# A change to a kernel

A Trainium2 kernel in Tile. Each change is traced through the code before it is run; then its result is given, and at the end why.

## The inputs

From the reference program:

~~~python
D_MODEL = 1024
BATCH = 1
SEQ = 128
DEPTH = 2
DEC_BATCH = 1
DEC_SEQ = 256
PAST_LEN = 128
GRID_W = 64
N_HEADS = 8
QK_NOPE = 64
QK_ROPE = 32
V_HEAD = 64
Q_LORA = 384
KV_LORA = 256
AXIS_ROPE = QK_ROPE // 2
ROPE_THETA = 10000.0
Q_BLOCK = 128
W_CONF = D_MODEL // 4
CONF_K = 31
W_SC = D_MODEL // 4
SC_K = 3
W_FN = D_MODEL // 4
FN_GROUPS = 4
FN_GROUP_W = W_FN // FN_GROUPS
N_BRANCH = 4
FF_HIDDEN = ((8 * D_MODEL // 3 + 255) // 256) * 256
EPS = 1e-6
OFF_QA = 0
OFF_KVA = OFF_QA + Q_LORA
OFF_CONF = OFF_KVA + KV_LORA + QK_ROPE
OFF_SC = OFF_CONF + 2 * W_CONF
OFF_FN = OFF_SC + 3 * W_SC
OFF_GATE = OFF_FN + W_FN
IN_COLS = OFF_GATE + N_BRANCH * D_MODEL
kernel_name = 'hybrid_mla_conv_fourier_diffusion_step'
_drawn_inputs = setup_inputs
def setup_inputs(seed: int = 0) -> dict:
    key = jax.random.key(seed)
    ks = iter(jax.random.split(key, 40))
    def nrm(shape, scale):
        return jax.random.normal(next(ks), shape, jnp.float32) * scale
    def gain(shape):
        return 1.0 + nrm(shape, 0.02)
    d = D_MODEL
    return {
        'x_prompt': nrm((BATCH, SEQ, d), 1.0),
        'x_sample': nrm((DEC_BATCH, DEC_SEQ, d), 1.0),
        'cache_ckv': nrm((DEC_BATCH, DEPTH, PAST_LEN, KV_LORA), 1.0),
        'cache_krope': nrm((DEC_BATCH, DEPTH, PAST_LEN, QK_ROPE), 1.0),
        'c': nrm((DEC_BATCH, d), 1.0),
        'c_ctx': nrm((d,), 1.0),
        'w_ada': nrm((DEPTH, d, 6 * d), 0.5 * d ** -0.5),
        'b_ada': nrm((DEPTH, 6 * d), 0.01),
        'g_norm1': gain((DEPTH, d)),
        'g_norm2': gain((DEPTH, d)),
        'w_in': nrm((DEPTH, d, IN_COLS), d ** -0.5),
        'g_qa': gain((DEPTH, Q_LORA)),
        'w_qb': nrm((DEPTH, Q_LORA, N_HEADS * (QK_NOPE + QK_ROPE)), Q_LORA ** -0.5),
        'g_kva': gain((DEPTH, KV_LORA)),
        'w_kvb': nrm((DEPTH, KV_LORA, N_HEADS * (QK_NOPE + V_HEAD)), KV_LORA ** -0.5),
        'w_o_mla': nrm((DEPTH, N_HEADS * V_HEAD, d), (N_HEADS * V_HEAD) ** -0.5),
        'w_conf_dw': nrm((DEPTH, CONF_K, W_CONF), CONF_K ** -0.5),
        'b_conf_dw': nrm((DEPTH, W_CONF), 0.01),
        'g_conf_ln': gain((DEPTH, W_CONF)),
        'b_conf_ln': nrm((DEPTH, W_CONF), 0.01),
        'w_conf_pw': nrm((DEPTH, W_CONF, d), W_CONF ** -0.5),
        'w_sc_conv': nrm((DEPTH, SC_K, W_SC), SC_K ** -0.5),
        'w_sc_out': nrm((DEPTH, W_SC, d), W_SC ** -0.5),
        'w_fn': nrm((DEPTH, W_FN, d), W_FN ** -0.5),
        'w_out': nrm((DEPTH, d, d), d ** -0.5),
        'w_ffn_gate': nrm((DEPTH, d, FF_HIDDEN), d ** -0.5),
        'w_ffn_up': nrm((DEPTH, d, FF_HIDDEN), d ** -0.5),
        'w_ffn_down': nrm((DEPTH, FF_HIDDEN, d), FF_HIDDEN ** -0.5),
        'g_final': gain((d,)),
    }
def setup_inputs(seed=0):
    import zlib
    import numpy as np
    out = dict(_drawn_inputs(seed))
    spreads = {}
    factors = {'cache_ckv': 5.12,
     'cache_krope': 8.0,
     'b_ada': 3.076,
     'g_norm1': 2.845,
     'g_norm2': 6.742,
     'g_qa': 8.0,
     'g_kva': 7.691,
     'b_conf_dw': 23.988,
     'g_conf_ln': 53.297,
     'b_conf_ln': 182.823,
     'g_final': 20.052}
    for name, (base, spread) in spreads.items():
        noise = np.random.default_rng([zlib.crc32(name.encode()), seed]).standard_normal(out[name].shape)
        drawn = base * np.exp(spread * noise) if base else spread * noise
        out[name] = __import__('jax').numpy.asarray(drawn.astype(out[name].dtype))
    for name, factor in factors.items():
        out[name] = (out[name] * factor).astype(out[name].dtype)
    return out
~~~

## The kernel

This version passes the check below. Parts that the changes do not touch are left out, as marked.

~~~python
from collections import deque
from contextlib import ExitStack
import numpy as np
import concourse.bass as bass
import concourse.tile as tile
from concourse import mybir
from concourse._compat import with_exitstack
from concourse.masks import make_identity
F32 = mybir.dt.float32
F32R = mybir.dt.float32r
AF = mybir.ActivationFunctionType
ALU = mybir.AluOpType
AX = mybir.AxisListType
D = 1024
DEPTH = 2
TP = 128
TS = 256
TT = TP + TS
NH = 8
FF = 2816
EPS = 1e-6
THIRDS = ((0, 7), (7, 14), (14, 22))
ADA_GAP = 2
PE_MODS = ((0, 2), (0, 4), (0, 3), (0, 5), (1, 5))
ROW_MODS = ((1, 1), (1, 0), (1, 2), (1, 4), (1, 3))
ROW_RATE = 0.78
FIRST_PREP = (((0, 1), (1, 0), (1, 1)), ((0, 2), (1, 2), (1, 3), (1, 4)), ((0, 3), (1, 5), (1, 6), (1, 7)),
              ((0, 4), (0, 5)), ((0, 6),), ((0, 7),))
N_RAW = 7
N_SPLIT = 3
AHEAD = 2
GATE_BUDGET = 1.8
BRANCHES = ((3, "w_fn", 2, 1), (2, "w_sc_out", 2, 0), (0, "w_o_mla", 4, 5), (1, "w_conf_pw", 2, 3))
N_R = 30
N_F = 24
PP = slice(0, TP)
SS = slice(TP, TT)
def _rope_perm():
    d = np.arange(32)
    return np.where(d % 16 < 8, d + 8, d - 8)
def _first_cols():
    raw = 640 + np.arange(32)
    tiles = [t * 128 + np.arange(128) for t in range(5)]
    return tiles + [np.concatenate([raw, raw, raw, raw[_rope_perm()]])]
def _layer_blocks(l):
    ar = np.arange(128)
    out = []
    def win(c0):
        return c0 + ar
    def tile8(tag, w, cols):
        for k in range(8):
            out.append((tag, w, l, k, cols))
    def k_outer(tag, tiles):
        for k in range(6):
            for w, cols in tiles:
                out.append((tag, w, l, k, cols))
        for w, cols in tiles:
            for k in (6, 7):
                out.append((tag, w, l, k, cols))
# ... lines 60 to 64 left out
    for t in range(2):
        tile8("fn", "w_in", win(1952 + t * 128))
    for h in range(NH):
        rope = h * 96 + 64 + np.arange(32)
# ... lines 69 to 89 left out
    for a, b in THIRDS:
        for t in range(max(a, 3), b):
            tile8("gu", "w_ffn_gate", win(t * 128))
            tile8("gu", "w_ffn_up", win(t * 128))
        for o in range(8):
            for k in range(a, b):
                out.append(("dn", "w_ffn_down", l, k, win(o * 128)))
    return out
def _plan():
    items = [("a", 0, 1, k) for k in range(8)]
    first = deque(("a", 0, 0, k) for k in range(8))
    bias = deque(("b", k) for k in range(8))
    ada = deque(("a", l, p, k) for l, p in PE_MODS for k in range(8))
    rows = deque(("d", l, p, t) for l, p in ROW_MODS for t in range(8))
    n_rows = len(rows)
    n = 0
    for l in range(DEPTH):
        blocks = _layer_blocks(l)
        n_m = sum(b[0] in ("gu", "dn") for b in blocks) // 8 + 6
        n0 = len(blocks) // 8 - n_m
        for i in range(0, len(blocks), 8):
            items.append(("m", blocks[i:i + 8]))
            n += 1
            j = i // 8 - n0 - 5
            if n <= 5:
                items += [first.popleft() for _ in range((0, 0, 1, 2, 2, 3)[n])]
            elif bias:
                items += [bias.popleft(), bias.popleft()]
            elif l == 0 and j > 0:
                while rows and n_rows - len(rows) < j * ROW_RATE:
                    items.append(rows.popleft())
            elif n % ADA_GAP == 0 and ada:
                items.append(ada.popleft())
    assert not ada and not rows
    return items
class _Slots:
    def __init__(self, pool, n, shape, dt, name):
        self.free = deque(pool.tile(shape, dt, name=f"{name}{i}") for i in range(n))
    def get(self):
        return self.free.popleft()
    def put(self, *ts):
        self.free.extend(ts)
class _Stream:
    def __init__(self, nc, ws, plan, raw_p, split_p, on_ada, before_chunk, mid_chunk):
        self.nc, self.ws, self.items = nc, ws, plan
        self.raw_p, self.split_p = raw_p, split_p
        self.on_ada, self.before_chunk, self.mid_chunk = on_ada, before_chunk, mid_chunk
        self.mains = [i for i, it in enumerate(plan) if it[0] == "m"]
        self.pos = 0
        self.m = 0
        self.n_split = 0
        self.n_dma = 0
        self.raw = {}
        self.halves = {}
        self.cur = None
        self.b = 8
        self.extra = {}
        self.issued = {}
        self.mid_done = True
    def _first_unread(self):
        i = self.pos
        limit = self.mains[self.n_split] if self.n_split < len(self.mains) else len(self.items)
        while i < len(self.items) and self.items[i][0] == "m" and i < limit:
            i += 1
        return i
    def load(self):
        top = min(self._first_unread() + N_RAW, len(self.items))
        while self.n_dma < top:
            i = self.n_dma
            n = 768 if self.items[i][0] == "b" else 1024
            t = self.raw_p.tile([128, 1024], F32, name="raw")
            self.nc.sync.dma_start(out=t[:, 0:n], in_=self.ws[i][:, 0:n])
            self.raw[i] = t
            self.issued[i] = self.m
            self.n_dma += 1
            if i in self.extra:
                self.extra.pop(i)()
    def _hi(self):
        i = self.mains[self.n_split]
        self.load()
        r = self.raw[i]
        hi = self.split_p.tile([128, 1024], F32R, name="whi")
        self.nc.scalar.copy(hi, r)
        self.halves[i] = [hi]
    def _split(self):
        i = self.mains[self.n_split]
        if i not in self.halves:
            self._hi()
        hi, r = self.halves[i][0], self.raw.pop(i)
        lo = self.split_p.tile([128, 1024], F32R, name="wlo")
        self.nc.vector.tensor_tensor(out=lo, in0=r, in1=hi.bitcast(F32), op=ALU.subtract)
        self.halves[i].append(lo)
        self.n_split += 1
    def hi_first(self):
        self._hi()
    def lo_first(self):
        self._split()
    def used(self):
        if self.b >= 4 and not self.mid_done:
            self.mid_done = True
            self.mid_chunk()
        if self.b < 8 or self.m < 4 or self.n_split == len(self.mains):
            return
        i = self.mains[self.n_split]
        self.load()
        if i in self.raw and self.issued[i] < self.m - 1 and i not in self.halves and self.n_split < self.m + AHEAD + 1:
            self._hi()
    def adas(self):
        while self.pos < len(self.items) and self.items[self.pos][0] != "m":
            self.load()
            self.on_ada(self.items[self.pos], self.raw.pop(self.pos))
            self.pos += 1
    def chunk(self):
        if not self.mid_done:
            self.mid_chunk()
        self.mid_done = False
        self.adas()
        self.before_chunk()
        while self.n_split < min(self.m + min(AHEAD, self.m) + 1, len(self.mains)):
            self.load()
            i = self.mains[self.n_split]
            if i not in self.raw or (self.n_split > self.m + 1 and i not in self.halves and self.issued[i] == self.m):
                break
            self._split()
        self.load()
        self.cur = self.halves.pop(self.pos)
        self.blocks = self.items[self.pos][1]
        self.pos += 1
        self.m += 1
        self.b = 0
    def block(self, tag, width=1):
        if self.b == 8:
            self.chunk()
        b = self.b
        assert self.blocks[b][0] == tag, (self.blocks[b][:4], tag)
        self.b += width
        return tuple(t[:, b * 128:(b + width) * 128] for t in self.cur)
class _Tasks:
    def __init__(self):
        self.q = deque()
        self.turn = 0
        self.last = 0
    def add(self, fn, cost=1.0, delay=1, name=None):
        self.q.append((fn, cost, delay, name))
    def first(self, fn, cost=1.0):
        self.q.appendleft((fn, cost, 0, None))
    def run(self, budget):
        self.turn += 1
        fresh = True
        while self.q and self.turn >= self.last + self.q[0][2] and (fresh or self.q[0][1] <= budget):
            fn, cost, _, _ = self.q.popleft()
            fn()
            budget -= cost
            fresh = False
            self.last = self.turn
        return budget
    def until(self, name):
        while any(t[3] == name for t in self.q):
            self.q.popleft()[0]()
        self.last = self.turn
@with_exitstack
def kernel_body(ctx: ExitStack, tc: tile.TileContext, ws, xin, vec, cv, cc, kr, tab_d, dft_d,
# ... lines 252 to 255 left out
    const = ctx.enter_context(tc.tile_pool(name="const", bufs=1))
    raw_p = ctx.enter_context(tc.tile_pool(name="raw_p", bufs=N_RAW))
    split_p = ctx.enter_context(tc.tile_pool(name="split_p", bufs=N_SPLIT))
    act_p = ctx.enter_context(tc.tile_pool(name="act_p", bufs=1))
    soft_p = ctx.enter_context(tc.tile_pool(name="soft_p", bufs=2))
    small = ctx.enter_context(tc.tile_pool(name="small", bufs=8))
    tr_p = ctx.enter_context(tc.tile_pool(name="tr_p", bufs=1))
    rt_p = ctx.enter_context(tc.tile_pool(name="rt_p", bufs=1))
    ps_acc = ctx.enter_context(tc.tile_pool(name="ps_acc", bufs=3, space=bass.MemoryType.PSUM))
    ps_s = ctx.enter_context(tc.tile_pool(name="ps_s", bufs=2, space=bass.MemoryType.PSUM))
    ps_t = ctx.enter_context(tc.tile_pool(name="ps_t", bufs=2, space=bass.MemoryType.PSUM))
    ps_a = ctx.enter_context(tc.tile_pool(name="ps_a", bufs=1, space=bass.MemoryType.PSUM))
    F = _Slots(act_p, N_F, [128, 400], F32, "f")
    R = _Slots(act_p, N_R, [128, 386], F32R, "r")
    x = const.tile([128, 8, TT], F32, name="x")
    vecs = const.tile([128, vec.shape[1]], F32, name="vecs")
    tab = const.tile([128, TS], F32, name="tab")
    dft = const.tile([128, 1536], F32, name="dft")
    ident = const.tile([128, 128], F32, name="ident")
    ones = {n: const.tile([128, 128], F32, name=f"ones{n}") for n in (1024, 384, 256)}
    eps = const.tile([128, 1], F32, name="eps")
    silu_c = const.tile([128, 8, 32], F32, name="silu_c")
    c_tmp = const.tile([128, 2, 8, 2], F32, name="c_tmp")
    mod = const.tile([128, DEPTH, 6, 8, 2], F32, name="mod")
    bias0 = const.tile([128, 6, 2], F32, name="bias0")
    gqa_s = const.tile([128, DEPTH, 3], F32, name="gqa_s")
    dw_h = const.tile([128, DEPTH, 2, 31], F32, name="dw_h")
    ln_h = const.tile([128, 2, DEPTH, 2], F32, name="ln_h")
    kT = const.tile([128, NH, 512], F32, name="kT")
    v_sb = const.tile([128, 4, 512], F32, name="v_sb")
    c_row = kT[:, 0:4, :].rearrange("p a b -> p (a b)")
    junk = v_sb.rearrange("p a b -> p (a b)")
    cpad = [const.tile([128, 429], F32, name=f"cpad{i}") for i in range(2)]
    spad = [const.tile([128, 387], F32, name=f"spad{i}") for i in range(2)]
    def vv(name, *shape):
        o, n = V0[name]
        a = vecs[:, o:o + n]
        if len(shape) == 2:
            return a.rearrange("p (a b) -> p a b", a=shape[0])
        if len(shape) == 3:
            return a.rearrange("p (a b c) -> p a b c", a=shape[0], b=shape[1])
        return a
    b_ada = vv("b_ada", DEPTH, 6, 8)
    g_norm = {1: vv("g_norm1", DEPTH, 8), 2: vv("g_norm2", DEPTH, 8)}
    g_qa = vv("g_qa", DEPTH, 3)
    g_kva = vv("g_kva", DEPTH, 2)
# ... lines 302 to 307 left out
    c_in = vv("c", 8, 2)
    dve, act, pe, pool = nc.vector, nc.scalar, nc.tensor, nc.gpsimd
    AT = slice(0, TT)
    HALVES = ((PP, 0), (SS, 1))
    def mm(out, lhsT, rhs, start=True, stop=True):
        pe.matmul(out, lhsT=lhsT, rhs=rhs, start=start, stop=stop)
    def mm3(out, w, m, start, stop, n=AT):
        mm(out, w[0], m[0][:, n], start, False)
        mm(out, w[0], m[1][:, n], False, False)
        mm(out, w[1], m[0][:, n], False, stop)
    def tt(out, a, b, op):
        dve.tensor_tensor(out=out, in0=a, in1=b, op=op)
    def ts(out, a, s, op):
        dve.tensor_scalar(out=out, in0=a, scalar1=s, scalar2=None, op0=op)
    def stt(out, a, s, b, op0, op1):
        dve.scalar_tensor_tensor(out=out, in0=a, scalar=s, in1=b, op0=op0, op1=op1)
    def actf(out, a, func, **k):
        act.activation(out=out, in_=a, func=func, **k)
    def tables(name):
        act.preload_act_table_set(name)
    def new_acc():
        return ps_acc.tile([128, 512], F32, name="acc")
    def new_s():
        return ps_s.tile([128, 512], F32, name="sps")
    def new_t():
        return ps_t.tile([128, 512], F32, name="tps")
    def sub_hi(src, hi, lo, n=AT):
        tt(lo[:, n], src, hi[:, n].bitcast(F32), ALU.subtract)
    def split(src, n=AT):
        hi, lo = R.get(), R.get()
        act.copy(hi[:, n], src)
        sub_hi(src, hi, lo, n)
        return hi, lo
    held = []
    def hold(*fns):
        old, held[:] = list(held), fns
        for fn in old:
            fn()
    def split_hi(src, n=AT):
        hi, lo = R.get(), R.get()
        act.copy(hi[:, n], src)
        return (hi, lo), lambda: sub_hi(src, hi, lo, n)
    urgent, tasks, slow = _Tasks(), _Tasks(), _Tasks()
    budget = [2.0]
    attn_at, attn_slot = {}, [0]
    ada_ps = [None]
    sh_pad = [None]
    def on_ada(item, raw):
        k = item[-1]
        if item[0] == "d":
            on_row(item, raw)
            return
        if k == 0:
            ada_ps[0] = ps_a.tile([128, 512], F32, name="adaps")
        ps = ada_ps[0]
        n = 192 if item[0] == "b" else 256
        lhsT = sh_pad[0][:, 32 * k:32 * k + 32] if item[0] == "b" else silu_c[:, k, :]
        for j in range(4):
            mm(ps[32 * j:32 * j + 32, 0:n], lhsT, raw[:, n * j:n * j + n], k == 0, k == 7)
        if k == 7:
            if item[0] == "b":
                F.put(sh_pad[0])
            urgent.add(lambda: ada_end(item, ps), 0.5, 0)
    def c_rows():
        nc.sync.dma_start(out=c_row, in_=cv[:, :].rearrange("r d -> (r d)").partition_broadcast(128))
    def c_rows_tanh():
        actf(junk, c_row, AF.Tanh, scale=0.5)
    def c_rows_silu(r):
        z = c_row[:, r * D:(r + 1) * D]
        stt(z, junk[:, r * D:(r + 1) * D], 1.0, z, ALU.add, ALU.mult)
    def on_row(item, raw):
        _, l, p, t = item
        for r in range(2):
            dve.scalar_tensor_tensor(out=junk[:, 0:D], in0=raw, scalar=0.5, in1=c_row[:, r * D:(r + 1) * D],
                                     op0=ALU.mult, op1=ALU.mult, accum_out=mod[:, l, p, t, r:r + 1])
        if t == 7:
            m = mod[:, l, p]
            tt(m, m, b_ada[:, l, p, :, None].to_broadcast([128, 8, 2]), ALU.add)
            mod_end(l, p, m)
    def mod_end(l, p, m):
        if p in (1, 4):
            g = g_norm[1 if p == 1 else 2][:, l, :, None].to_broadcast([128, 8, 2])
            stt(m, m, 1.0, g, ALU.add, ALU.mult)
        elif p == 2:
            ts(m, m, 0.5, ALU.mult)
    def ada_end(item, ps):
        tr = tr_p.tile([128, 256], F32, name="tr")
        if item[0] == "b":
            dve.transpose(out=tr[:, 0:192], in_=ps[:, 0:192])
            dve.tensor_copy(bias0, tr[:, 0:192].rearrange("p (t c) -> p t c", c=32)[:, :, 0:2])
            return
        _, l, p, _ = item
        dve.transpose(out=tr, in_=ps[:, 0:256])
        m = mod[:, l, p]
        tt(m, tr.rearrange("p (t c) -> p t c", c=32)[:, :, 0:2],
           b_ada[:, l, p, :, None].to_broadcast([128, 8, 2]), ALU.add)
        mod_end(l, p, m)
        if p == 0 and l == 0:
            t = F.get()
            sh_pad[0] = t
            dve.memset(t[:, 0:256], 0.0)
            dve.tensor_copy(t[:, 0:256].rearrange("p (k c) -> p k c", c=32)[:, :, 0:2], m)
    def before_chunk():
        urgent.run(9.0)
        for fn in attn_at.get((attn_slot[0], "pe"), ()):
            fn()
    def mid_chunk():
        for fn in attn_at.get((attn_slot[0], "use"), ()):
            fn()
        attn_slot[0] += 1
        slow.run(max(tasks.run(budget[0]), 0.0))
    st = _Stream(nc, ws, plan, raw_p, split_p, on_ada, before_chunk, mid_chunk)
    def proj(tag, hs, out):
        n = len(hs)
        for k in range(n):
            mm3(out, st.block(tag), hs[k], k == 0, k == n - 1)
            st.used()
    def add_sq(src, acc):
        sq = F.get()
        actf(sq[:, AT], src, AF.Square)
        if acc is None:
            return sq
        tt(acc[:, AT], acc[:, AT], sq[:, AT], ALU.add)
        F.put(sq)
        return acc
    def rstd_a(acc, n, ps, start=True):
        mm(ps[:, AT], ones[n], acc[:, AT], start)
        F.put(acc)
        y, a = F.get(), F.get()
        actf(a[:, AT], ps[:, AT], AF.Ln, bias=eps[:, 0:1])
        actf(y[:, AT], a[:, AT], AF.Exp, scale=-0.5)
        return y, a, ps
    def rstd_b(s):
        y, a, ps = s
        tt(a[:, AT], y[:, AT], y[:, AT], ALU.mult)
        stt(a[:, AT], ps[:, AT], EPS, a[:, AT], ALU.add, ALU.mult)
        dve.tensor_scalar(out=a[:, AT], in0=a[:, AT], scalar1=-0.5, scalar2=1.5, op0=ALU.mult, op1=ALU.add)
        tt(y[:, AT], y[:, AT], a[:, AT], ALU.mult)
        F.put(a)
        return y
    norm = {}
    tail_ps = new_t()
    def mods(l, which):
        return (mod[:, l, 1], mod[:, l, 0]) if which == 1 else (mod[:, l, 4], mod[:, l, 3])
    def scale_x(o, src, dst, A):
        for n, j in HALVES:
            ts(dst[:, n], src[:, n], A[:, o, j:j + 1], ALU.mult)
    def x_done(o, l, which):
        xv = x[:, o, :]
        if o == 0:
            tables("natural_log_exp_and_others")
        if which is None:
            xa = F.get()
            ts(xa[:, AT], xv, g_fin[:, o:o + 1], ALU.mult)
            norm["xa", o] = xa
            if o == 7:
                mm(tail_ps[:, AT], ones[1024], norm["ss"][:, AT], True, False)
                norm["ss"] = None
            norm["ss"] = add_sq(xv, norm.get("ss"))
            return
        A, B = mods(l, which)
        xa = F.get()
        scale_x(o, xv, xa, A)
        (hi, lo), low = split_hi(xa[:, AT])
        pool.tensor_copy(hi[:, TT:TT + 2], B[:, o, :])
        pool.tensor_tensor(out=lo[:, TT:TT + 2], in0=B[:, o, :], in1=hi[:, TT:TT + 2].bitcast(F32),
                           op=ALU.subtract)
        norm["xa", o] = xa
        norm["xs", o] = (hi, lo)
        sq = F.get()
        actf(sq[:, AT], xv, AF.Square)
        def add():
            if o == 0:
                norm["ss"] = sq
            else:
                tt(norm["ss"][:, AT], norm["ss"][:, AT], sq[:, AT], ALU.add)
                F.put(sq)
        hold(low, add)
        if o == 7:
            hold()
    def make_h(k, B):
        t = norm.pop(("xa", k))
        hi, lo = R.get(), R.get()
        for n, j in HALVES:
            actf(hi[:, n], t[:, n], AF.Identity, bias=B[:, k, j:j + 1])
            stt(lo[:, n], t[:, n], B[:, k, j:j + 1], hi[:, n].bitcast(F32), ALU.add, ALU.subtract)
        F.put(t)
        return hi, lo
    def k_outer(l, which, evac, plain=False):
        ps = [new_acc() for _ in range(3)] + [new_s() for _ in range(2)] + [new_t()]
        w2 = AT if plain else slice(0, TT + 2)
        B = mods(l, which)[1]
        h = []
        rstd = None
        def finish(i):
            t = norm["xa", i]
            tt(t[:, AT], t[:, AT], rstd[:, AT], ALU.mult)
        for k in range(6):
            for t in range(6):
                mm3(ps[t][:, w2], st.block("ko"), norm["xs", k], k == 0, False, w2)
                st.used()
                if plain and t == 0:
                    for fn, i in FIRST_PREP[k]:
                        (prep, square)[fn](i)
            R.put(*norm.pop(("xs", k)))
            if k == (3 if plain else 0):
                state = rstd_a(norm.pop("ss"), 1024, new_t())
            elif k == (4 if plain else 1):
                rstd = rstd_b(state)
            elif k == (5 if plain else 2):
                for i in range(8):
                    finish(i)
            elif k > 2 and not plain:
                h += [make_h(len(h) + i, B) for i in range(2)]
        for t in range(6):
            for k in (6, 7):
                mm3(ps[t][:, w2], st.block("ko"), norm["xs", k], False, k == 7, w2)
                st.used()
            if t == 2 and plain:
                h += [make_h(i, B) for i in range(8)]
            evac(t, ps[t], rstd)
            if t < 2 and not plain:
                h += [make_h(len(h) + i, B) for i in range(1)]
        for k in (6, 7):
            R.put(*norm.pop(("xs", k)))
        F.put(rstd)
        return h
    def bias_of(ps):
        b = small.tile([128, 2], F32, name="bias")
        dve.tensor_copy(b, ps[:, TT:TT + 2])
        return b
    ctx_in = {}
    def load_ctx(l):
        nc.sync.dma_start(out=kT[64:96, :, TP:2 * TP], in_=kr[l][:, None, :].to_broadcast([32, NH, TP]))
        ctx_in[l] = F.get()
        nc.sync.dma_start(out=ctx_in[l][:, 0:256], in_=cc[l])
    def start():
        act.dma_start(out=vecs, in_=vec)
        def load_x(a, b):
            for k in range(a, b):
                nc.sync.dma_start(out=x[:, k, :], in_=xin[:, k, :])
        def consts():
            load_ctx(0)
            nc.sync.dma_start(out=tab[64:128, :], in_=tab_d)
            nc.sync.dma_start(out=dft, in_=dft_d)
        st.extra[8] = lambda: load_x(0, 4)
        st.extra[9] = lambda: load_x(4, 8)
        st.extra[30] = consts
        dve.memset(silu_c, 0.0)
        dve.memset(eps, EPS)
        for n, t in ones.items():
            dve.memset(t, 1.0 / n)
        make_identity(nc, ident)
        for t in cpad + spad:
            pool.memset(t, 0.0)
        z, th = c_tmp[:, 0], c_tmp[:, 1]
        ts(z, c_in, 0.5, ALU.mult)
        actf(th, z, AF.Tanh)
        stt(silu_c[:, :, 0:2], th, 1.0, z, ALU.add, ALU.mult)
        tables("natural_log_exp_and_others")
        ts(gqa_s, g_qa, float(96.0 ** -0.5), ALU.mult)
        ts(dw_h, w_dw, 0.5, ALU.mult)
        ts(ln_h[:, 0], g_ln, 0.5, ALU.mult)
        ts(ln_h[:, 1], b_ln, 0.5, ALU.mult)
        st.adas()
        st.hi_first()
        urgent.run(9.0)
        st.lo_first()
        prep(0)
    def prep(o):
        t = F.get()
        for n, j in HALVES:
            actf(t[:, n], x[:, o, n], AF.Copy, scale=mod[:, 0, 1, o, j:j + 1])
        norm["xs", o] = split(t[:, AT])
        norm["xa", o] = t
    def square(o):
        sq = F.get()
        actf(sq[:, AT], x[:, o, :], AF.Square)
        if o == 0:
            norm["ss"] = sq
        else:
            acc = norm["ss"]
            pool.tensor_tensor(out=acc[:, AT], in0=acc[:, AT], in1=sq[:, AT], op=ALU.add)
            F.put(sq)
    def mixers(l):
        if l:
            load_ctx(l)
        lat = {}
        lat_b = [bias0[:, t] for t in range(6)] if l == 0 else []
        def add_bias(t, b):
            for n, j in HALVES:
                actf(lat[t][:, n], lat[t][:, n], AF.Identity, bias=b[:, j:j + 1])
        def evac_first(t, ps, rstd):
            u = F.get()
            lat[t] = u
            tt(u[:, AT], ps[:, AT], rstd[:, AT], ALU.mult)
            if l:
                lat_b.append(bias_of(ps))
        h = k_outer(l, 1, evac_first, plain=l == 0)
        nrm = {}
        qn, ckv_s, ckv_pc = [], [], []
        def lat_bias():
            for t in range(6):
                add_bias(t, lat_b[t])
        def lat_sq():
            for key, ks in (("q", (0, 1, 2)), ("c", (3, 4))):
                for k in ks:
                    nrm[key] = add_sq(lat[k][:, AT], nrm.get(key))
        def lat_rstd_a():
            tables("natural_log_exp_and_others")
            nrm["q"] = rstd_a(nrm["q"], 384, new_t())
            nrm["c"] = rstd_a(nrm["c"], 256, new_t())
        def lat_rstd_b():
            for key in "qc":
                nrm[key] = rstd_b(nrm[key])
        def lat_scale():
            for k in range(5):
                u = lat[k]
                g, r = (gqa_s[:, l, k:k + 1], nrm["q"]) if k < 3 else (g_kva[:, l, k - 3:k - 2], nrm["c"])
                stt(u[:, AT], u[:, AT], g, r[:, AT], ALU.mult, ALU.mult)
            F.put(nrm["q"], nrm["c"])
            for k in range(2):
                pool.dma_start(out=out_ckv[l][:, k, :], in_=lat[3 + k][:, PP])
            for k in range(3):
                hi = R.get()
                act.copy(hi[:, AT], lat[k][:, AT])
                qn.append((hi, R.get()))
            for k in range(2):
                u = lat[3 + k]
                hi, lo = R.get(), R.get()
                act.copy(hi[:, 0:TS], u[:, SS])
                ckv_s.append((hi, lo))
                hi, lo = R.get(), R.get()
                act.copy(hi[:, 0:TP], u[:, PP])
                act.copy(hi[:, TP:2 * TP], ctx_in[l][:, k * TP:(k + 1) * TP])
                ckv_pc.append((hi, lo))
        def lat_lo():
            for k in range(3):
                sub_hi(lat[k][:, AT], *qn[k])
            for k in range(2):
                u = lat[3 + k]
                sub_hi(u[:, SS], *ckv_s[k], slice(0, TS))
                sub_hi(u[:, PP], *ckv_pc[k], slice(0, TP))
                sub_hi(ctx_in[l][:, k * TP:(k + 1) * TP], *ckv_pc[k], slice(TP, 2 * TP))
            F.put(ctx_in[l], *(lat[k] for k in range(5)))
        def key_rope():
            u = lat[5]
            act.copy(kT[64:96, 0, PP], u[64:96, PP])
            rt = rt_p.tile([128, TS], F32, name="rt")
            tt(rt[64:96, :], u[96:128, SS], tab[96:128, :], ALU.mult)
            tt(kT[64:96, 0, 256:512], u[64:96, SS], tab[64:96, :], ALU.mult)
            tt(kT[64:96, 0, 256:512], kT[64:96, 0, 256:512], rt[64:96, :], ALU.add)
            F.put(u)
            pool.dma_start(out=out_kr[l], in_=kT[64:96, 0, PP])
        def key_rope_all():
            act.copy(kT[64:96, 1:NH, PP], kT[64:96, 0:1, PP].to_broadcast([32, NH - 1, TP]))
            act.copy(kT[64:96, 1:NH, 256:512], kT[64:96, 0:1, 256:512].to_broadcast([32, NH - 1, TS]))
        def lat_tasks():
            tasks.add(lat_bias, 0.0)
            tasks.add(lat_sq, 1.5, 0)
            tasks.add(key_rope, 1.1, 1)
            tasks.add(lat_rstd_a, 0.0, 1)
            tasks.add(lat_rstd_b, 3.3)
            tasks.add(lat_scale, 2.4, 0)
            tasks.add(lat_lo, 2.8)
            tasks.add(key_rope_all, 0.0, 1, "lat")
# ... lines 674 to 690 left out
        def tap(i, j):
            if j == 0:
                co.append(F.get())
            o = co[i]
            if j == 0:
                dve.tensor_scalar(out=o[:, 0:399], in0=cpad[i][:, 0:399], scalar1=dw_h[:, l, i, 0:1],
                                  scalar2=b_dw[:, l, i:i + 1], op0=ALU.mult, op1=ALU.add)
            else:
                stt(o[:, 0:399], cpad[i][:, j:j + 399], dw_h[:, l, i, j:j + 1], o[:, 0:399],
                    ALU.mult, ALU.add)
# ... lines 701 to 718 left out
        def sc_conv(i):
            s = F.get()
            ts(s[:, 0:385], spad[i][:, 0:385], w_sc[:, l, i, 0:1], ALU.mult)
            for j in (1, 2):
                stt(s[:, 0:385], spad[i][:, j:j + 385], w_sc[:, l, i, j:j + 1], s[:, 0:385],
                    ALU.mult, ALU.add)
            g = gb[i]
            tt(g[:, PP], g[:, PP], s[:, 0:128], ALU.mult)
            tt(g[:, SS], g[:, SS], s[:, 129:385], ALU.mult)
            F.put(s)
        def sc_split(i):
            c_in2.append(split(gb[i][:, AT]))
            F.put(gb[i])
        for i in range(2):
            tasks.add(lambda i=i: sc_conv(i), 1.9, 0)
        fn, d_f, d_in = [], [], []
# ... lines 735 to 755 left out
        def four2(i):
            ps = new_acc()
            a = four[0, i]
            mm(ps[:, PP], a[:, 0:128], dft[:, 1280:1408], True, False)
            mm(ps[:, PP], a[:, 128:256], dft[:, 1408:1536], False, True)
            for t in range(2):
                a = four[1 + t, i]
                mm(ps[:, SS], a[:, 0:128], dft[:, 256 + 256 * t:512 + 256 * t], t == 0, False)
                mm(ps[:, SS], a[:, 128:256], dft[:, 768 + 256 * t:1024 + 256 * t], False, t == 1)
            F.put(*(four[t, i] for t in range(3)))
            four["ps"] = ps
        def four3():
            t = F.get()
            act.copy(t[:, AT], four["ps"][:, AT])
            d_f.append(t)
        def d_split(i):
            d_in.append(split(d_f[i][:, AT]))
            F.put(d_f[i])
# ... lines 774 to 784 left out
        def ln_mean():
            ln["ps"] = ps = new_acc()
            for n, c in ((PP, 0), (SS, 143)):
                for i in range(2):
                    mm(ps[:, n], ones[256], co[i][:, c:c + n.stop - n.start], i == 0, i == 1)
        def ln_center():
            ps = ln["ps"]
            for i in range(2):
                z = F.get()
                tt(z[:, PP], co[i][:, 0:128], ps[:, PP], ALU.subtract)
                tt(z[:, SS], co[i][:, 143:399], ps[:, SS], ALU.subtract)
                F.put(co[i])
                ln[i] = z
        def ln_sq():
            for i in range(2):
                ln["ss"] = add_sq(ln[i][:, AT], ln.get("ss"))
        def ln_rstd_a():
            tables("natural_log_exp_and_others")
            ln["r"] = rstd_a(ln["ss"], 256, new_acc())
            tables("exp_and_others")
# ... lines 805 to 816 left out
        def ln_silu():
            for i in range(2):
                z, t = ln[i], ln["t", i]
                stt(z[:, AT], t[:, AT], 1.0, z[:, AT], ALU.add, ALU.mult)
                F.put(t)
                b_in.append(split(z[:, AT]))
                F.put(z)
# ... lines 824 to 826 left out
        for hd in range(NH):
# ... lines 828 to 832 left out
            rt = rt_p.tile([128, TS], F32, name="rt")
# ... lines 834 to 850 left out
        def scores(hd):
            q = qT[hd]
            ps = [new_s() for _ in range(2)]
            for b in range(2):
                mm(ps[b][:, AT], q[0:96, 128 + 128 * b:256 + 128 * b], kT[0:96, hd, 128:512])
            mm(ps[0][:, TT:512], q[0:96, PP], kT[0:96, hd, PP])
            heads[hd] = ps
        def parts(ps):
            return ((ps[0][:, AT], 0, 384), (ps[1][:, AT], 384, 768), (ps[0][:, TT:512], 768, 896))
        def exps(hd):
            ps = heads[hd]
            mx = small.tile([128, 3], F32, name="mx")
            sm = small.tile([128, 3], F32, name="sm")
            for j, (s, _, _) in enumerate(parts(ps)):
                dve.tensor_reduce(out=mx[:, j:j + 1], in_=s, axis=AX.X, op=ALU.max, negate=True)
            p = soft_p.tile([128, 896], F32, name="p")
            for j, (s, a, b) in enumerate(parts(ps)):
                actf(p[:, a:b], s, AF.Exp, bias=mx[:, j:j + 1], accum_out=sm[:, j:j + 1])
            heads[hd] = (p, sm, ps)
        def shares(hd):
            p, sm, ps = heads[hd]
            dve.reciprocal(out=sm, in_=sm)
            for j, (_, a, b) in enumerate(parts(ps)):
                actf(p[:, a:b], p[:, a:b], AF.Copy, scale=sm[:, j:j + 1])
            heads[hd] = [p, None, None]
        def turn(hd):
            p = heads[hd][0]
            ps = [new_t() for _ in range(2)]
            for j in range(2):
                cols = (256, 640, 768) if j else (0, 384, 128, 512)
                for i, c in enumerate(cols):
                    pe.transpose(ps[j][:, i * 128:(i + 1) * 128], p[:, c:c + 128], ident)
            heads[hd][2] = ps
        def turned(hd):
            pT = soft_p.tile([128, 896], F32, name="pT")
            for j in range(2):
                n = 384 if j else 512
                act.copy(pT[:, 512 * j:512 * j + n], heads[hd][2][j][:, 0:n])
            heads[hd][1] = pT
# ... lines 890 to 902 left out
        def valued(pr):
            o_in[pr] = split(o_in[pr][:, AT])
            F.put(qT[2 * pr], qT[2 * pr + 1])
        attn_at.clear()
        attn_slot[0] = 0
        def at(slot, kind, fn, *a):
            attn_at.setdefault((slot, kind), []).append(lambda: fn(*a))
        for p in range(4):
# ... lines 911 to 947 left out
        def gate():
            ps = new_acc()
            proj("gate", h, ps[:, AT])
            t = F.get()
            actf(t[:, AT], ps[:, AT], AF.Tanh, scale=0.5)
            return t
        merged = []
        for (br, _, _, lag), name, src in zip(BRANCHES, "dcab", (d_in, c_in2, o_in, b_in)):
# ... lines 956 to 992 left out
        for o in range(8):
            ps = new_acc()
            proj("wo", merged, ps[:, AT])
            if o == 7:
                for t in merged:
                    R.put(*t)
            x_update(o, ps, mod[:, l, 2])
            x_done(o, l, 2)
    def x_update(o, ps, g):
        for n, j in HALVES:
            stt(x[:, o, n], ps[:, n], g[:, o, j:j + 1], x[:, o, n], ALU.mult, ALU.add)
    def ffn(l):
        hid = {}
        first = {}
        def evac_gu(t, ps, rstd):
            b = bias_of(ps)
            u = F.get()
            tt(u[:, AT], ps[:, AT], rstd[:, AT], ALU.mult)
            first[t] = (u, b)
            if t % 2 == 0:
                for n, j in HALVES:
                    actf(u[:, n], u[:, n], AF.Silu, bias=b[:, j:j + 1])
        def first_mul(i):
            s, (u, b) = first[2 * i][0], first[2 * i + 1]
            for n, j in HALVES:
                stt(u[:, n], u[:, n], b[:, j:j + 1], s[:, n], ALU.add, ALU.mult)
            F.put(s)
        def first_split(i):
            u = first[2 * i + 1][0]
            hid[i] = split(u[:, AT])
            F.put(u)
        h = k_outer(l, 2, evac_gu)
        budget[0] = 2.0
        for i in range(3):
            tasks.add(lambda i=i: first_mul(i), 0.7)
            tasks.add(lambda i=i: first_split(i), 0.5, 0, "hid")
        for n_third, (a, b) in enumerate(THIRDS):
            for t in range(max(a, 3), b):
# ... lines 1031 to 1035 left out
                proj("gu", h, ps[:, AT])
                tt(s[:, AT], s[:, AT], ps[:, AT], ALU.mult)
                if t == 21:
                    for r in h:
                        R.put(*r)
                hid[t], low = split_hi(s[:, AT])
                hold(low, lambda s=s: F.put(s))
            tasks.until("hid")
            hold()
            for o in range(8):
                ps = new_acc()
                for k in range(a, b):
                    mm3(ps[:, AT], st.block("dn"), hid[k], k == a, k == b - 1)
                    st.used()
                if o == 7:
                    for k in range(a, b):
                        R.put(*hid.pop(k))
                x_update(o, ps, mod[:, l, 5])
                if n_third == 2:
                    x_done(o, l + 1, 1 if l + 1 < DEPTH else None)
    with tc.manual_schedule():
        st.load()
        start()
        for l in range(DEPTH):
            mixers(l)
            ffn(l)
        rstd = rstd_b(rstd_a(norm.pop("ss"), 1024, tail_ps, False))
        for o in range(8):
            xa = norm["xa", o]
            tt(xa[:, AT], xa[:, AT], rstd[:, AT], ALU.mult)
            (nc.sync if o % 2 else nc.scalar).dma_start(out=out_x[:, o, :], in_=xa[:, AT])
def _vec_layout():
    sizes = [("c", 16), ("b_ada", DEPTH * 48), ("g_norm1", DEPTH * 8), ("g_norm2", DEPTH * 8),
             ("g_qa", DEPTH * 3), ("g_kva", DEPTH * 2), ("w_conf_dw", DEPTH * 62), ("b_conf_dw", DEPTH * 2),
             ("g_conf_ln", DEPTH * 2), ("b_conf_ln", DEPTH * 2), ("w_sc_conv", DEPTH * 6), ("g_final", 8)]
    out, o = {}, 0
    for n, s in sizes:
        out[n] = (o, s)
        o += s
    return out
def _tables():
    inv = (np.float32(10000.0) ** (-np.arange(0, 16, 2, dtype=np.float32) / np.float32(16))).astype(np.float32)
    pos = np.arange(TS)
    d = np.arange(32)
    p = np.where(d[:, None] < 16, pos[None] // 64, pos[None] % 64).astype(np.float32)
    ang = (p * inv[d % 8][:, None]).astype(np.float32)
    sign = np.where(d % 16 < 8, -1.0, 1.0)[:, None]
    tab = np.concatenate([np.cos(ang), sign * np.sin(ang)]).astype(np.float32)
    def cs(n):
        i = np.arange(n)
        a = 2 * np.pi * ((i[:, None] * i[None]) % n) / n
        return np.cos(a) / np.sqrt(n), np.sin(a) / np.sqrt(n)
    c64, s64 = (np.kron(np.eye(2), m) for m in cs(64))
# ... lines 1089 to 1091 left out
    return tab, dft.astype(np.float32)
def _layout(inp):
    a = {k: np.asarray(v) for k, v in inp.items()}
    ws = []
    for it in _plan():
        if it[0] == "b":
            w = a["w_in"][0][it[1] * 128:(it[1] + 1) * 128][:, np.concatenate(_first_cols())]
            w = w.reshape(128, 6, 4, 32).transpose(0, 2, 1, 3).reshape(128, 768)
            ws.append(np.concatenate([w, w[:, 0:256]], axis=1))
        elif it[0] == "d":
            _, l, p, t = it
            ws.append(a["w_ada"][l][:, p * D + t * 128:p * D + (t + 1) * 128].T)
        elif it[0] == "a":
            _, l, p, k = it
            w = a["w_ada"][l][k * 128:(k + 1) * 128, p * D:(p + 1) * D]
            ws.append(w.reshape(128, 8, 4, 32).transpose(0, 2, 1, 3).reshape(128, 1024))
        else:
            ws.append(np.concatenate([a[w][l][k * 128:(k + 1) * 128][:, cols] for _, w, l, k, cols in it[1]],
                                     axis=1))
    ws = np.ascontiguousarray(np.stack(ws))
    def feat(m):
        m = m.reshape(m.shape[:-1] + (m.shape[-1] // 128, 128))
        return np.moveaxis(m, -1, 0)
    xt = np.concatenate([a["x_prompt"][0], a["x_sample"][0]], axis=0)
# ... lines 1116 to 1120 left out
    }
    for n in ("b_ada", "g_norm1", "g_norm2", "g_qa", "g_kva", "b_conf_dw", "g_conf_ln", "b_conf_ln", "g_final"):
        vecs[n] = feat(a[n])
    vec = np.ascontiguousarray(np.concatenate([vecs[n].reshape(128, -1) for n in _vec_layout()], axis=1))
    cc = np.ascontiguousarray(feat(a["cache_ckv"][0]).transpose(1, 0, 3, 2).reshape(DEPTH, 128, 256))
    kr = np.ascontiguousarray(a["cache_krope"][0].transpose(0, 2, 1))
    tab, dft = _tables()
    cv = np.ascontiguousarray(np.stack([a["c_ctx"], a["c"][0]]))
    return {"ws": ws, "xin": xin, "vec": vec, "cv": cv, "cc": cc, "kr": kr, "tab": tab, "dft": dft}
_OUTS = [(128, 8, TT), (DEPTH, 128, 2, TP), (DEPTH, 32, TP)]
def kernel(**inputs):
# ... lines 1132 to 1136 left out
    for name, a in _layout(inputs).items():
        arrays[f"in_{name}"] = a
        args.append(nc.dram_tensor(f"in_{name}", a.shape, mybir.dt.from_np(a.dtype), kind="ExternalInput").ap())
    for i, shape in enumerate(_OUTS):
        args.append(nc.dram_tensor(f"out_{i}", shape, F32, kind="ExternalOutput").ap())
# ... lines 1142 to 1144 left out
    ox, ockv, okr = (r.results[0][f"out_{i}"] for i in range(3))
    y = np.ascontiguousarray(ox.transpose(2, 1, 0).reshape(TT, D))
    ckv = np.ascontiguousarray(ockv.transpose(0, 3, 2, 1).reshape(DEPTH, TP, 256))
    krope = np.ascontiguousarray(okr.transpose(0, 2, 1))
    return y[None, :TP], y[None, TP:], ckv[None], krope[None]
~~~

## The check

Each version is built for the chip and then run in the instruction-level simulator with its race detector on. The run must end, and the outputs must be finite and agree with the reference within bounds. A version can fail by a data race, a semaphore race, a deadlock, NaN or inf, wrong values, a read of memory that it has not written, or a refusal by the build. The simulator fills memory that was never written with NaN and refuses most reads of bytes that still belong to an earlier tile. Tile gives a tile its slot at its first write; tiles of one tag take their slots in the order in which the code first writes them, while other ready work may be reordered; a deadlock over slots is found when the kernel is built. The race detector takes semaphore waits and drains, with what follows from them, as order. Queue order serves between TensorE's matmuls and transposes, except in the row-tile case below; on another engine it does not order a compute instruction's write after an earlier compute instruction's read, whatever the distance. It also counts as data races, when nothing orders them, two engines on one PSUM bank and 32-partition quadrant, reads included; two matmuls from different row tiles of one tiling mode into one bank and quadrant; and two Pool instructions in which different Q7 cores both read or both write the same 16 partitions, the cores being counted from each operand's start partition. A wait on an engine's compute instruction covers its earlier compute instructions. Most reads of SBUF or PSUM bytes last written under another tensor's name are refused, padding included.

## Change 1, to the kernel above

~~~diff
--- before.py
+++ after.py
@@ -24,8 +24,8 @@
 PE_MODS = ((0, 2), (0, 4), (0, 3), (0, 5), (1, 5))
 ROW_MODS = ((1, 1), (1, 0), (1, 2), (1, 4), (1, 3))
 ROW_RATE = 0.78
-FIRST_PREP = (((0, 1), (1, 0), (1, 1)), ((0, 2), (1, 2), (1, 3), (1, 4)), ((0, 3), (1, 5), (1, 6), (1, 7)),
-              ((0, 4), (0, 5)), ((0, 6),), ((0, 7),))
+FIRST_PREP = ("p1 w p2", "s0 s1 p3", "w s2 s3", "p4 w s4 p5 s5", "s6 s7 p6 w", "p7 w")
+FIRST_ADA = (2, 1, 2, 2, 0, 0)
 N_RAW = 7
 N_SPLIT = 3
 AHEAD = 2
@@ -96,7 +96,8 @@
                 out.append(("dn", "w_ffn_down", l, k, win(o * 128)))
     return out
 def _plan():
-    items = [("a", 0, 1, k) for k in range(8)]
+    items = [("h", 0, k) for k in range(4)]
+    half = deque(("h", 1, k) for k in range(4))
     first = deque(("a", 0, 0, k) for k in range(8))
     bias = deque(("b", k) for k in range(8))
     ada = deque(("a", l, p, k) for l, p in PE_MODS for k in range(8))
@@ -111,8 +112,10 @@
             items.append(("m", blocks[i:i + 8]))
             n += 1
             j = i // 8 - n0 - 5
-            if n <= 5:
-                items += [first.popleft() for _ in range((0, 0, 1, 2, 2, 3)[n])]
+            if n <= 3:
+                items += [half.popleft() for _ in range((0, 0, 2, 2)[n])]
+            if n <= 6:
+                items += [first.popleft() for _ in range((0, 0, 0, 0, 1, 3, 4)[n])]
             elif bias:
                 items += [bias.popleft(), bias.popleft()]
             elif l == 0 and j > 0:
@@ -158,7 +161,8 @@
             i = self.n_dma
             n = 768 if self.items[i][0] == "b" else 1024
             t = self.raw_p.tile([128, 1024], F32, name="raw")
-            self.nc.sync.dma_start(out=t[:, 0:n], in_=self.ws[i][:, 0:n])
+            for c in ((0, 512), (512, 1024)) if i == self.mains[0] else ((0, n),):
+                self.nc.sync.dma_start(out=t[:, c[0]:c[1]], in_=self.ws[i][:, c[0]:c[1]])
             self.raw[i] = t
             self.issued[i] = self.m
             self.n_dma += 1
@@ -180,22 +184,32 @@
         self.nc.vector.tensor_tensor(out=lo, in0=r, in1=hi.bitcast(F32), op=ALU.subtract)
         self.halves[i].append(lo)
         self.n_split += 1
-    def hi_first(self):
-        self._hi()
-    def lo_first(self):
+    def split_next(self):
+        self.load()
         self._split()
+    def split_first(self):
+        r = self.raw.pop(self.mains[0])
+        hi, lo = (self.split_p.tile([128, 1024], F32R, name=n) for n in ("whi", "wlo"))
+        self.halves[self.mains[0]] = [hi, lo]
+        self.n_split = 1
+        for n in (slice(0, 512), slice(512, 1024)):
+            self.nc.scalar.copy(hi[:, n], r[:, n])
+            yield
+            self.nc.vector.tensor_tensor(out=lo[:, n], in0=r[:, n], in1=hi[:, n].bitcast(F32), op=ALU.subtract)
+            yield
     def used(self):
         if self.b >= 4 and not self.mid_done:
             self.mid_done = True
             self.mid_chunk()
-        if self.b < 8 or self.m < 4 or self.n_split == len(self.mains):
+        if self.b < 8 or self.m < 7 or self.n_split == len(self.mains):
             return
         i = self.mains[self.n_split]
         self.load()
         if i in self.raw and self.issued[i] < self.m - 1 and i not in self.halves and self.n_split < self.m + AHEAD + 1:
             self._hi()
-    def adas(self):
-        while self.pos < len(self.items) and self.items[self.pos][0] != "m":
+    def adas(self, most=99):
+        while most and self.pos < len(self.items) and self.items[self.pos][0] != "m":
+            most -= 1
             self.load()
             self.on_ada(self.items[self.pos], self.raw.pop(self.pos))
             self.pos += 1
@@ -205,7 +219,7 @@
         self.mid_done = False
         self.adas()
         self.before_chunk()
-        while self.n_split < min(self.m + min(AHEAD, self.m) + 1, len(self.mains)):
+        while self.n_split < min(self.m + (AHEAD if self.m > 5 else 0) + 1, len(self.mains)):
             self.load()
             i = self.mains[self.n_split]
             if i not in self.raw or (self.n_split > self.m + 1 and i not in self.halves and self.issued[i] == self.m):
@@ -360,6 +374,14 @@
         if k == 0:
             ada_ps[0] = ps_a.tile([128, 512], F32, name="adaps")
         ps = ada_ps[0]
+        if item[0] == "h":
+            for e in range(2):
+                for j in range(4):
+                    mm(ps[32 * j:32 * j + 32, 0:128], silu_c[:, 2 * k + e, :],
+                       raw[:, 512 * e + 128 * j:512 * e + 128 * j + 128], k + e == 0, 2 * k + e == 7)
+            if k == 3:
+                urgent.add(lambda: ada_end(item, ps), 0.5, 0)
+            return
         n = 192 if item[0] == "b" else 256
         lhsT = sh_pad[0][:, 32 * k:32 * k + 32] if item[0] == "b" else silu_c[:, k, :]
         for j in range(4):
@@ -384,9 +406,9 @@
             m = mod[:, l, p]
             tt(m, m, b_ada[:, l, p, :, None].to_broadcast([128, 8, 2]), ALU.add)
             mod_end(l, p, m)
-    def mod_end(l, p, m):
+    def mod_end(l, p, m, t=slice(0, 8)):
         if p in (1, 4):
-            g = g_norm[1 if p == 1 else 2][:, l, :, None].to_broadcast([128, 8, 2])
+            g = g_norm[1 if p == 1 else 2][:, l, t, None].to_broadcast([128, t.stop - t.start, 2])
             stt(m, m, 1.0, g, ALU.add, ALU.mult)
         elif p == 2:
             ts(m, m, 0.5, ALU.mult)
@@ -395,6 +417,14 @@
         if item[0] == "b":
             dve.transpose(out=tr[:, 0:192], in_=ps[:, 0:192])
             dve.tensor_copy(bias0, tr[:, 0:192].rearrange("p (t c) -> p t c", c=32)[:, :, 0:2])
+            return
+        if item[0] == "h":
+            t = slice(4 * item[1], 4 * item[1] + 4)
+            dve.transpose(out=tr[:, 0:128], in_=ps[:, 0:128])
+            m = mod[:, 0, 1, t]
+            tt(m, tr[:, 0:128].rearrange("p (t c) -> p t c", c=32)[:, :, 0:2],
+               b_ada[:, 0, 1, t, None].to_broadcast([128, 4, 2]), ALU.add)
+            mod_end(0, 1, m, t)
             return
         _, l, p, _ = item
         dve.transpose(out=tr, in_=ps[:, 0:256])
@@ -507,14 +537,16 @@
                 mm3(ps[t][:, w2], st.block("ko"), norm["xs", k], k == 0, False, w2)
                 st.used()
                 if plain and t == 0:
-                    for fn, i in FIRST_PREP[k]:
-                        (prep, square)[fn](i)
+                    first_prep(k)
             R.put(*norm.pop(("xs", k)))
-            if k == (3 if plain else 0):
+            if plain and k == 2:
+                st.adas()
+                urgent.run(9.0)
+            if k == (4 if plain else 0):
                 state = rstd_a(norm.pop("ss"), 1024, new_t())
-            elif k == (4 if plain else 1):
+            elif k == (5 if plain else 1):
                 rstd = rstd_b(state)
-            elif k == (5 if plain else 2):
+            elif k == 2 and not plain:
                 for i in range(8):
                     finish(i)
             elif k > 2 and not plain:
@@ -523,9 +555,17 @@
             for k in (6, 7):
                 mm3(ps[t][:, w2], st.block("ko"), norm["xs", k], False, k == 7, w2)
                 st.used()
-            if t == 2 and plain:
-                h += [make_h(i, B) for i in range(8)]
             evac(t, ps[t], rstd)
+            if plain:
+                st.adas(FIRST_ADA[t])
+                if t == 0:
+                    for i in range(8):
+                        finish(i)
+                elif t == 3:
+                    urgent.run(9.0)
+                    h += [make_h(i, B) for i in range(8)]
+                elif t == 4:
+                    st.split_next()
             if t < 2 and not plain:
                 h += [make_h(len(h) + i, B) for i in range(1)]
         for k in (6, 7):
@@ -550,9 +590,10 @@
             load_ctx(0)
             nc.sync.dma_start(out=tab[64:128, :], in_=tab_d)
             nc.sync.dma_start(out=dft, in_=dft_d)
-        st.extra[8] = lambda: load_x(0, 4)
-        st.extra[9] = lambda: load_x(4, 8)
+        for i, a, b in ((3, 0, 1), (4, 1, 2), (5, 2, 4), (10, 4, 5), (11, 5, 8)):
+            st.extra[i] = lambda a=a, b=b: load_x(a, b)
         st.extra[30] = consts
+        st.load()
         dve.memset(silu_c, 0.0)
         dve.memset(eps, EPS)
         for n, t in ones.items():
@@ -570,10 +611,22 @@
         ts(ln_h[:, 0], g_ln, 0.5, ALU.mult)
         ts(ln_h[:, 1], b_ln, 0.5, ALU.mult)
         st.adas()
-        st.hi_first()
+        st.load()
+        w = st.split_first()
+        next(w)
         urgent.run(9.0)
-        st.lo_first()
-        prep(0)
+        t = F.get()
+        scale_x(0, x[:, 0, :], t, mod[:, 0, 1])
+        norm["xs", 0] = split(t[:, AT])
+        norm["xa", 0] = t
+        for _ in w:
+            pass
+    def first_prep(k):
+        for fn in FIRST_PREP[k].split():
+            if fn == "w":
+                st.split_next()
+            else:
+                (prep if fn[0] == "p" else square)(int(fn[1]))
     def prep(o):
         t = F.get()
         for n, j in HALVES:
@@ -1054,7 +1107,6 @@
                 if n_third == 2:
                     x_done(o, l + 1, 1 if l + 1 < DEPTH else None)
     with tc.manual_schedule():
-        st.load()
         start()
         for l in range(DEPTH):
             mixers(l)
@@ -1098,6 +1150,9 @@
             w = a["w_in"][0][it[1] * 128:(it[1] + 1) * 128][:, np.concatenate(_first_cols())]
             w = w.reshape(128, 6, 4, 32).transpose(0, 2, 1, 3).reshape(128, 768)
             ws.append(np.concatenate([w, w[:, 0:256]], axis=1))
+        elif it[0] == "h":
+            w = a["w_ada"][0][it[2] * 256:(it[2] + 1) * 256, D + it[1] * 512:D + (it[1] + 1) * 512]
+            ws.append(w.reshape(2, 128, 4, 4, 32).transpose(1, 0, 3, 2, 4).reshape(128, 1024))
         elif it[0] == "d":
             _, l, p, t = it
             ws.append(a["w_ada"][l][:, p * D + t * 128:p * D + (t + 1) * 128].T)
~~~

### Trace

1. The hunks, in order.
- `FIRST_PREP` becomes strings, and `FIRST_ADA = (2, 1, 2, 2, 0, 0)` is new.
- `_plan` starts with four `("h", 0, k)` items, spreads four `("h", 1, k)` and moves the `first` and `bias` items later.
- `load` cuts the first main chunk into two DMAs.
- `split_next` and `split_first` replace `hi_first` and `lo_first`. `used` starts at m=7, `adas` takes `most`, and `chunk` splits ahead only for m>5.
- `on_ada`, `mod_end` and `ada_end` gain the "h" form (tag `adaps`, `tr`, half of `mod[:,0,1]`).
- `k_outer` moves the preps, rstd, finish, ada and `make_h` of the plain case.
- `start` moves the x loads and `st.load()`, and prepares x0 on DVE.
- `_layout` packs "h".

2. Plan indices. h0 takes 0-3 and m1 is 4. m2 is 5, then h1 k0,k1 at 6,7. m3 is 8, then h1 k2,k3 at 9,10. m4 is 11, then a0 at 12. m5 is 13, then a1-a3 at 14-16. m6 is 17, then a4-a7 at 18-21. m7 is 22 (b 23,24), m8 is 25 (26,27), m9 is 28 (29,30), m10 is 31 (32,33). The counts are 0+1+3+4=8 firsts, 4 halves and 8 biases. All deques drain, and extra keys 3, 4, 5, 10, 11 and 30 all exist.

3. Does "h" carry the right columns? The source block is 256 rows by 512 columns, `reshape(2,128,4,4,32).transpose(1,0,3,2,4)`, so the column is 512e+128j+32t+c. The matmul reads `512*e+128*j` for 128 columns, with `silu_c[:, 2*k+e, :]` for rows 256k+128e. The output `ps[32j+r, 32t+c]` is transposed in 32x32 blocks to `tr[32j+c, 32t+r]`, which is feature 128t+32j+c. The bias and gain slices have 4 entries, as `m` does. Start is true only at k=e=0, once in each quadrant j, and stop at 2k+e=7. The values agree.

4. Start. `st.load()` runs after the extras are set. With pos=0, top=7, so items 0-6 fill seven raw slots and x0-x3 are queued. In `adas`, pos 1, 2, 3 load items 7, 8, 9, each after an earlier item's matmuls are emitted. At pos 4 the load takes item 10 and x4. `split_first` pops raw 4, and both its halves are written before any chunk. `whi` and `wlo` are named through `name=`, which is also how `_Slots` keeps its tiles apart. `urgent.run` writes `mod[:,0,1,0:4]` before `scale_x(0, ...)`. That operation is DVE on SBUF with a [128,1] scalar, which is legal.

5. Chunk 1 (m=0). The limit is 1 and n_split=1, so nothing is split. The load takes item 11 with x5-x7, leaving 5-11 outstanding, seven. At k=0, "p1 w p2" splits item 5 and prepares 1 and 2 from mod half 0. At k=1, "s0 s1 p3" sets `norm["ss"]` with square 0 first.

6. Chunk 2 pops halves[5], loads 12 and has 6-12 outstanding. At k=2 "w" splits item 8, already raw. Chunk 3 begins at k=2, t=4: `adas` handles 6 and 7, a new `adaps` whose predecessor was transposed in step 4. It loads 13-15, with 9-15 outstanding. After k=2, `st.adas()` consumes 9 and 10 and `urgent.run` fills `mod[:,0,1,4:8]`.

7. Are preps 4-7 after that write? "p4" is at k=3, "p6" at k=4 and "p7" at k=5, all later in emission. x4-x7 are already queued. At k=3 the load takes 17 (11-17, seven) and splits 11. Each `xs` k exists before its use at k. All eight squares are done at k=4, t=0, and `rstd_a` pops `ss` after k=4.

8. Split slots, three per tag. At k=5 "w" splits 17 while 11 (current) and 13 are held. The tile needs the slot of 8, whose matmuls, chunk 3, are all emitted. There is no slot cycle here. Chunk 5 handles item 12 (a0), with `adaps` free since step 6, and loads to 20.

9. Second loop. At t=0 `evac` uses rstd, written after k=5. `adas(2)` takes 14 and 15, then finish scales eight `xa`. At t=1 item 16 goes and 22 loads. Chunk 6 opens at t=2: limit 6, n_split 6, loads 23 and 24, with 18-24 outstanding. t=2 takes 18 and 19, and t=3 takes 20 and 21, which is k=7. `urgent.run` then writes `mod[:,0,0]` and `sh_pad`, and `make_h` reads B after that. R holds 4+16=20 of 30. At t=4 `adas(0)` does nothing, the load takes 28 (22-28, seven) and 22 is split.

10. Chunk 7 (m=6) has limit 9. It loads 29 and splits 25. Item 28 was issued at m=6, so it breaks. whi holds 22, 25 and the free slot of 17. Chunk 8 starts the b items with `sh_pad` present, and `adaps` was read at t=3. Item 30 brings `consts` in chunk 8.

11. PSUM: `ps_t` has ps[5] and the rstd tile. `tail_ps` is not written until the end, so two slots suffice.

12. The biases now finish one chunk later, at items 32 and 33, read in chunk 11's `adas`, with `bias0` written in its `before_chunk`; earlier it was chunk 10. Could `lat_bias` read `bias0` first? The call of `lat_tasks` that queues it for layer 0 is in left-out lines. Six chunks are the first projections. If the four conf tiles of 7-10 come first and `lat_tasks` follows them, the first possible run is chunk 11's `mid_chunk`, after the write. The printed lines neither show a violation nor close it. The F slot `sh_pad` also lives one chunk longer. The total of F at that point cannot be formed.

13. Later ada items begin at n=12 instead of 10. The mixer has about 73 chunks (6+12+3+2+32+10+8), if the left-out blocks are as the weight shapes imply. Even n to 78 gives 34 items, and (0,5) ends at 74, before the first "dn" near chunk 88. (0,2) ends at 26, (0,4) at 42 and (0,3) at 58, ahead of "wo". The last six fit in layer 1, so the assert holds.

14. New neighbours: the square adds on Pool start at partition 0, each core on its own partitions, with the accumulator dependence seen by Tile. `tr` is read only in its written 128 columns. The two-part DMA of item 4 covers all 1024 columns before the split reads them.

15. Weighing: raw slots peak at seven, never above, and every prep follows its mod half. The riskiest access whose order is shown is `prep(4)` reading `mod[:,0,1,4]`, closed by `urgent.run(9.0)` after k=2. The remaining doubt is `bias0` against `lat_bias`, which lies in unseen lines. The forecast is that the version passes.

Verdict before the run: it passes the check (chance of passing: 80 in 100).

### Result

The version passed the check.

## Why change 1 passed

A near version read memory that it had not written, or went out of bounds:

~~~text
RuntimeError: Attempt to read data for sbuf tensor x_145 (id: 60) accessed memory that's uninitialized
~~~

From that version to this one:

~~~diff
--- before.py
+++ after.py
@@ -26,5 +26,5 @@
 ROW_RATE = 0.78
 FIRST_PREP = ("p1 w p2", "s0 s1 p3", "w s2 s3", "p4 w s4 p5 s5", "s6 s7 p6 w", "p7 w")
-FIRST_ADA = (2, 1, 1, 1, 0, 0)
+FIRST_ADA = (2, 1, 2, 2, 0, 0)
 N_RAW = 7
 N_SPLIT = 3
@@ -116,5 +116,5 @@
                 items += [half.popleft() for _ in range((0, 0, 2, 2)[n])]
             if n <= 6:
-                items += [first.popleft() for _ in range((0, 0, 0, 0, 1, 2, 5)[n])]
+                items += [first.popleft() for _ in range((0, 0, 0, 0, 1, 3, 4)[n])]
             elif bias:
                 items += [bias.popleft(), bias.popleft()]
@@ -594,4 +594,5 @@
             st.extra[i] = lambda a=a, b=b: load_x(a, b)
         st.extra[30] = consts
+        st.load()
         dve.memset(silu_c, 0.0)
         dve.memset(eps, EPS)
@@ -1107,5 +1108,4 @@
                     x_done(o, l + 1, 1 if l + 1 < DEPTH else None)
     with tc.manual_schedule():
-        st.load()
         start()
         for l in range(DEPTH):
~~~

The order most easily broken is that of the x loads. They are issued only inside `load`, by `if i in self.extra:` at the moment item i is issued. The first `load` issues items 0 to 6, and keys 3, 4 and 5 carry x0, x1 and x2-x3. So the keys must be registered first. This version keeps that right with `st.load()` placed in `start` after the loop that sets `st.extra[i]`. Items 10 and 11 come later and bring x4 and x5-x7.

The near version called `st.load()` before `start()`. Items 3, 4 and 5 were then issued against an empty `extra`, and since `n_dma` never goes back, the loads of x0 to x3 were never emitted. Its message names an uninitialized read of `x_145`. That is likely the tile `x`, first read in emission order by `scale_x(0, x[:, 0, :], t, mod[:, 0, 1])`. The message does not name the reader. The early call was harmless in the kernel before the change, because its lowest keys were 8 and 9, beyond the seven items of the first `load`. The deciding rule comes from the code; that such a read is refused comes from the message.

On a chip. No chip run of this version is shown, and a pass in the simulator leaves that open.

The trace in hindsight. The forecast was right. Step 4 decided it: "`st.load()` runs after the extras are set", with x0-x3 queued among items 0-6. The recount gives the same item numbers, seven raw slots at the peak, 20 R tiles, and 34 items for even n from 12 to 78. Step 15 names `prep(4)` as the riskiest access; it does hold, but the near version broke at the x loads, which step 4 had closed. Step 12 rested on left-out lines for `lat_bias` and the F slots, and step 13 on assumed blocks for the 73 chunks. The pass settles the open doubt about `bias0` and the F slots for the simulator.

To carry over. When loads hang on hooks keyed by an item index, and a change lowers the keys or moves the first load call, list which indices that call issues and check that every hook is registered before it.
